# A change to a kernel

A Trainium2 kernel in raw Bass. Each change is traced through the code before it is run; then its result is given, and at the end why.

## The inputs

From the reference program:

~~~python
D_MODEL = 1024
BATCH = 1
SEQ = 512
DEPTH = 1
DEC_BATCH = 8
DEC_SEQ = 1
PAST_LEN = 256
PAGE_SIZE = 128
MIX_W = D_MODEL
GROUP_W = MIX_W // 4
POOL_W = GROUP_W
POOL_WINDOWS = (2, 4, 8, 16)
POOL_GROUP = POOL_W // len(POOL_WINDOWS)
POOL_KEEP = max(POOL_WINDOWS) - 1
RG_W = GROUP_W
RG_HEADS = 4
RG_BLOCK = RG_W // RG_HEADS
RG_CONV = 4
RG_C = 8.0
HEAD_DIM = 64
N_HEADS = GROUP_W // HEAD_DIM
N_KV = 2
GQA = N_HEADS // N_KV
CMP_BLOCK = 32
CMP_STRIDE = 16
SEL_BLOCK = 64
SEL_TOPK = 16
WINDOW = 512
Q_BLOCK = 128
SC_W = GROUP_W
SC_CONV = 3
N_GROUPS = 4
EXP_PER_GROUP = 8
N_EXPERTS = N_GROUPS * EXP_PER_GROUP
TOP_E = 2
D_EXPERT = 512
MOE_BLOCK = 128
EPS = 1e-6
SPLIT_SIZES = (POOL_W, RG_W, RG_W, N_HEADS * HEAD_DIM, 6 * N_KV * HEAD_DIM, 3 * N_HEADS, 3 * SC_W)
N_IN = sum(SPLIT_SIZES)
kernel_name = 'hymba_pool_rglru_nsa_shortconv_hmoe_step'
~~~

The reference program's inputs, by name, type and shape:

~~~text
x_prompt: float32 [1, 512, 1024]
x_sample: float32 [8, 1, 1024]
cache_nsa: float32 [1, 20, 128, 4, 2, 64]
state_win_kv: float32 [1, 8, 256, 2, 2, 64]
state_pool: float32 [1, 8, 15, 256]
state_rg_conv: float32 [1, 8, 3, 256]
state_rg_h: float32 [1, 8, 256]
state_sc_conv: float32 [1, 8, 2, 256]
page_table: int32 [8, 2]
norm_mix_g: float32 [1, 1024]
w_in: float32 [1, 1024, 2572]
pool_w: float32 [1, 4, 64, 64]
pool_scale: float32 [1, 256]
rg_conv_w: float32 [1, 4, 256]
rg_conv_b: float32 [1, 256]
rg_w_a: float32 [1, 4, 64, 64]
rg_b_a: float32 [1, 256]
rg_w_x: float32 [1, 4, 64, 64]
rg_b_x: float32 [1, 256]
rg_lambda: float32 [1, 256]
nsa_phi: float32 [1, 2, 2048, 64]
nsa_phi_b: float32 [1, 2, 64]
nsa_qk_g: float32 [1, 4, 64]
sc_conv_w: float32 [1, 3, 256]
sc_conv_b: float32 [1, 256]
mix_out_g: float32 [1, 1024]
w_out: float32 [1, 1024, 1024]
norm_ffn_g: float32 [1, 1024]
router_group_w: float32 [1, 1024, 4]
router_group_b: float32 [1, 4]
router_expert_w: float32 [1, 1024, 32]
router_expert_b: float32 [1, 32]
exp_w_gu: float32 [1, 32, 1024, 1024]
exp_w_down: float32 [1, 32, 512, 1024]
~~~

## The kernel

This version passes the check below. Parts that the changes do not touch are left out, as marked.

~~~python
import concourse.bass as bass
from concourse import mybir
from contextlib import ExitStack
F32 = mybir.dt.float32
BF16 = mybir.dt.bfloat16
I32 = mybir.dt.int32
U32 = mybir.dt.uint32
ALU = mybir.AluOpType
ACT = mybir.ActivationFunctionType
X_AXIS = mybir.AxisListType.X
D = 1024
SEQ = 512
NS = 8
T = SEQ + NS
HALF = T // 2
PAST = 256
PAGE = 128
GW = 256
HD = 64
NTILE = 5
KC = D // 128
# ... lines 22 to 24 left out
N_CMP_P = SEQ // 16
N_CMP_S = PAST // 16
N_CHUNK = N_CMP_P + NS * N_CMP_S
# ... lines 28 to 33 left out
EPS = 1e-6
# ... lines 35 to 39 left out
W_LAST = 256 + 12
NORM_STEP = 8
N_PAIR = 16
TILES = [4, 0, 1, 2, 3]
PROJ_TILES = [0, 4, 1, 2, 3]
PAGE_BUFS = 4
SAMPLES_AT = {1: (0,), 2: (1, 2), 3: (3, 4, 5), "end": (6, 7)}
ROWS = [128] * 4 + [NS]
COL = [0, 128, 256, 384, SEQ]
P_POOL_SCALE, P_CONV_W, P_CONV_B, P_BA, P_BX, P_LAM = 0, 2, 10, 12, 14, 16
P_SC_W, P_SC_B, P_OUT_G, P_PHI_B, P_QG, P_KCG, P_FFN_G, P_ROWS = 18, 24, 26, 34, 36, 37, 38, 46
def psum_jobs():
    jobs, turn = [], [0]
    def take(name, bank=None):
        if bank is None:
            bank = turn[0] % 6
            turn[0] += 1
        jobs.append((name, bank))
    def feature(g, halves=(0, 1)):
# ... lines 59 to 68 stand in the diff
        if i < 4:
            take(f"B{i}")
            take(f"C{i}")
        if i == 0:
            take("params")
            take("states")
        if last is not None:
            take(f"K{last}")
            if last < 4:
                take(f"R{last}")
        for b in SAMPLES_AT.get(i, ()):
# ... lines 80 to 85 stand in the diff
        take(f"sR{b}")
# ... lines 87 to 94 stand in the diff
    take("VT")
    take("cs")
# ... lines 97 to 99 left out
    feature("R")
# ... lines 101 to 119 left out
        for kv in range(2):
# ... lines 121 to 125 left out
        for kv in range(2):
# ... lines 127 to 155 left out
def layer_kernel(nc, a, o):
    jobs = psum_jobs()
    bank_of, turn_of, uses = {}, {}, [0] * 8
    for name, bank in jobs:
# ... lines 160 to 162 left out
    with ctx:
# ... lines 164 to 167 left out
        class Region:
            def __init__(self, name, floats):
                self.t, self.n, self.at = sb(name, [128, floats]), floats, 0
            def cut(self, floats, pattern=None, **dims):
                assert self.at + floats <= self.n, (self.at, floats, self.n)
                v = self.t[:, self.at:self.at + floats]
                self.at += floats
                return v.rearrange(pattern, **dims) if pattern else v
            def rewind(self, at=0):
                self.at = at
        reg_a = Region("reg_a", 12288)
        reg_b = Region("reg_b", 12288)
        reg_x = Region("reg_x", 5120)
        reg_h = Region("reg_h", 5120)
# ... lines 182 to 188 stand in the diff
        xn = reg_h.cut(5120, "p (t d) -> p t d", t=5)
        xnT = reg_b.cut(8 * T, "p (c t) -> p c t", c=8)
        w_slot = [reg_w.cut(2048, "p (c n) -> p c n", c=8) for _ in range(W_SLOTS)]
        w_last = reg_w.t[:, 6144:6144 + 8 * W_LAST].rearrange("p (c n) -> p c n", c=8)
        reg_h.rewind()
        rows = reg_h.cut(2560, "p (t f) -> p t f", t=5)
        win = reg_h.cut(1280, "p (t f) -> p t f", t=5)
# ... lines 196 to 209 stand in the diff
        vw_cache = reg_a.cut(2048, "p (b g f) -> p b g f", b=NS, g=2)
        smp_kT = [reg_a.cut(514, "p (r t) -> p r t", r=2) for _ in range(2)]
        reg_b.at = 6208
# ... lines 213 to 271 left out
        scale = reg_h.cut(20)
# ... lines 273 to 291 left out
        ident = small.cut(128)
        ones = small.cut(128)
# ... lines 294 to 304 left out
        params = small.cut(P_ROWS)
# ... lines 306 to 316 left out
        rt_w = small.cut(KC * 36, "p (c e) -> p c e", c=KC)
        rt_b = small.cut(36)
# ... lines 319 to 324 stand in the diff
        hrs = small.cut(40, "p (t h) -> p t h", t=5)
        gates = small.cut(60, "p (t h) -> p t h", t=5)
# ... lines 327 to 352 left out
        bank = [ctx.enter_context(nc.psum_tensor(f"bank{i}", [128, 512], F32)) for i in range(8)]
        x1_dram = nc.dram_tensor("ffn_in", [2 * T, D // 2], F32, kind="Internal").ap()
        x1_rows = x1_dram.rearrange("(t s) n -> t (s n)", s=2)
        bank_full = [sem(f"bank_full{i}") for i in range(8)]
        bank_read = [sem(f"bank_read{i}") for i in range(8)]
# ... lines 358 to 364 stand in the diff
            att_max att_pv cmp_max cmp_exp cmp_scaled yn_made yn_ss yn_rs yn_scaled sq_made nrm_made tails_made
            tails_stored x1_ss x1_asked x1_rs rtw_scaled x_reloaded yT_ready routed kc_squared yn_sq
# ... lines 367 to 373 stand in the diff
        smp_loaded = [sem(f"smp_loaded{i}") for i in range(PAGE_BUFS)]
        gu_loaded = [[sem(f"gu_loaded{i}_{part}") for part in range(GU_PARTS)] for i in range(3)]
        down_half_done = [sem("first_down_done"), S["down_done"]]
        gu_part_done = [sem(f"gu_part_done{part}") for part in range(GU_PARTS - 1)] + [S["gu_done"]]
        down_loaded = [[sem(f"down_loaded{i}_{half}") for half in range(2)] for i in range(3)]
        x_gathered = [sem(f"x_gathered{i}") for i in range(2)]
        y_scattered = [sem(f"y_scattered{i}") for i in range(2)]
        def claim(eng, job):
            if turn_of[job]:
                eng.wait_ge(bank_read[bank_of[job]], turn_of[job])
            return bank[bank_of[job]]
        def filled(ins, job):
            ins.then_inc(bank_full[bank_of[job]], 1)
        def taken(eng, job):
            eng.wait_ge(bank_full[bank_of[job]], turn_of[job] + 1)
            return bank[bank_of[job]]
        def copied(ins, job):
            ins.then_inc(bank_read[bank_of[job]], 1)
        def drained(eng, job):
            eng.wait_ge(bank_read[bank_of[job]], turn_of[job] + 1)
# ... lines 394 to 417 left out
        @block.sync
# ... lines 419 to 425 stand in the diff
                width = W_LAST if n == W_SLOTS - 1 else 256
# ... lines 427 to 434 left out
            for half in range(2):
                lo = 64 * half
                eng.dma_start(par_rows[P_PHI_B:P_PHI_B + 2, lo:lo + 64], a["nsa_phi_b"].rearrange("l c d -> (l c) d")).then_inc(S["par_loaded"], 16)
# ... lines 438 to 441 left out
            eng.dma_start(st_pool[:, :], a["state_pool"].rearrange("l b k c -> (l b k) c")).then_inc(S["states_loaded"], 16)
# ... lines 443 to 452 stand in the diff
                eng.dma_start(pool_w[lo:lo + 64, j, lo:lo + 64], a["pool_w"][0, k]).then_inc(S["blocks_loaded"], 16)
# ... lines 454 to 456 left out
            for b in range(NS):
                k = b % PAGE_BUFS
                if b >= PAGE_BUFS:
                    eng.wait_ge(bank_full[bank_of[f"sK{b - PAGE_BUFS}"]], turn_of[f"sK{b - PAGE_BUFS}"] + 1)
# ... lines 461 to 468 stand in the diff
            readers = ["A3", "A3", "B3", "C3", "FU11", "FX11"]
# ... lines 470 to 476 left out
            eng.dma_start(rt_b[:, 0:4], a["router_group_b"].rearrange("l d -> (l d)").partition_broadcast(128)).then_inc(S["rtw_loaded"], 16)
            eng.dma_start(rt_b[:, 4:36], a["router_expert_b"].rearrange("l d -> (l d)").partition_broadcast(128)).then_inc(S["rtw_loaded"], 16)
# ... lines 479 to 481 left out
            for h in range(4):
                eng.dma_start(ynsa[0:NS, 4, HD * h:HD * h + HD], smp_o2[h:32:4, :]).then_inc(S["smp_o_moved"], 16)
            eng.wait_ge(S["qk_normed"], NTILE)
            eng.dma_start(o["rows_p"].rearrange("l b (t p) c k d -> p (l b t) (c k d)", p=128), rows[:, 0:4, :]).then_inc(S["rows_stored"], 16)
            eng.dma_start(o["rows_s"].rearrange("l b t c k d -> (l b t) (c k d)"), rows[0:NS, 4, :]).then_inc(S["rows_stored"], 16)
            eng.dma_start(o["win_p"].rearrange("l b (t p) c k d -> p (l b t) (c k d)", p=128), win[:, 0:4, :]).then_inc(S["rows_stored"], 16)
            eng.dma_start(o["win_s"].rearrange("l b t c k d -> (l b) t (c k d)")[:, PAST - 1, :], win[0:NS, 4, :]).then_inc(S["rows_stored"], 16)
            eng.wait_ge(bank_full[bank_of["FB11"]], turn_of["FB11"] + 1)
            for half in range(2):
                src = a["w_out"].rearrange("l (c p) n -> p (l c) n", p=128)[:, :, 512 * half:512 * half + 512]
                eng.dma_start(w_out[half], src).then_inc(S["wout_loaded"], 16)
# ... lines 493 to 496 left out
            def load_gu(e, g, free=None, parts=range(GU_PARTS)):
                width = KC // GU_PARTS
                for part in parts:
# ... lines 500 to 502 left out
                    src = gu_dram[bass.ds(e, 1)].rearrange("e p s c n -> (e p) s c n")[:, lo // 4, lo % 4:lo % 4 + width, :]
                    eng.dma_start(gu_w[g][:, lo:lo + width, :], src).then_inc(gu_loaded[g][part], 16)
            def load_down(e, g, free=None):
                for half in range(2):
                    if free is not None:
                        eng.wait_ge(down_half_done[half], free)
                    src = down_dram[bass.ds(e, 1)].rearrange("e p s c n -> (e p) s c n")[:, half]
                    eng.dma_start(down_w[g][:, half], src).then_inc(down_loaded[g][half], 16)
# ... lines 511 to 519 left out
            eng.wait_ge(S["yn_sq"], NTILE)
# ... lines 521 to 543 left out
            eng.sem_inc(S["outputs_done"], 1)
# ... lines 545 to 548 left out
        def _(eng):
            link = chain_of(eng, "pool_chain")
            link(eng.memset(ident, 0.0))
            eng.affine_select(out=ident, in_=ident, compare_op=ALU.not_equal, fill=1.0, base=0, pattern=[[-1, 128]], channel_multiplier=1).then_inc(S["ident_made"], 1)
# ... lines 553 to 562 left out
            eng.sem_inc(S["blocks_zeroed"], 1)
# ... lines 564 to 593 left out
            eng.sem_inc(S["consts_made"], 1)
# ... lines 595 to 636 left out
            drained(eng, "params")
            eng.wait_ge(S["rtw_loaded"], 16 * 4)
            eng.tensor_tensor(rt_w, rt_w, params[:, P_FFN_G:P_FFN_G + 8].unsqueeze(2).to_broadcast([128, KC, 36]), ALU.mult).then_inc(S["rtw_scaled"], 1)
# ... lines 640 to 646 left out
            eng.wait_ge(S["ffn_in_stored"], 16 * NTILE)
            eng.wait_ge(S["x1_stored"], 16 * NTILE)
# ... lines 649 to 655 left out
            with eng.Fori(0, rounds) as r:
                n = N_EXP * r
                eng.wait_ge(S["idx_made"], r + 1)
                eng.sem_inc(S["gather_asked"], 1)
                gather(0)
                gather(1)
                for e in range(N_EXP):
                    if e + 2 < N_EXP:
                        eng.wait_ge(S["xe_turned"], n + e + 1)
                        eng.sem_inc(S["gather_asked"], 1)
                        gather(e + 2)
                    eng.wait_ge(S["y_copied"], n + e + 3)
                    eng.sem_inc(S["scatter_asked"], 1)
                    if e:
                        eng.wait_ge(y_scattered[(e - 1) % 2], 16 * N_EXP * r + 32 * ((e + 1) // 2))
                        eng.sem_inc(S["scatter_asked"], 1)
                    add_rows(e)
                for b in range(2):
                    eng.wait_ge(y_scattered[b], 16 * N_EXP * (r + 1))
                    eng.sem_inc(S["scatter_asked"], 1)
                eng.sem_inc(S["round_scattered"], 1)
        @block.scalar
# ... lines 678 to 691 stand in the diff
                    eng.wait_ge(bank_full[bank_of["xTb3"]], turn_of["xTb3"] + 1)
# ... lines 693 to 698 stand in the diff
                    copy(rows[0:NS, 4, 256:512], ps[64:64 + NS, 0:256])
# ... lines 700 to 712 stand in the diff
                if i == 4:
                    eng.wait_ge(S["params_made"], 1)
                v = ps[:, 0:4 * r].rearrange("p (g t) -> p g t", g=4)
                eng.activation(qT[:, :, c:c + r], v[:, 0:2, :], ACT.Copy, scale=qg_scaled)
# ... lines 717 to 726 stand in the diff
                    drained(eng, "K4")
                copy(smp_kT[b % 2][:, :, 256:257], kT[:, :, SEQ + b:SEQ + b + 1])
                ps = taken(eng, f"sK{b}")
                copied(copy(smp_kT[b % 2][:, :, 0:256], ps[:, :].rearrange("p (r t) -> p r t", r=2)), f"sK{b}")
            for n, i in enumerate(PROJ_TILES):
                kv_rows(n, i)
                if i == 0:
# ... lines 734 to 736 left out
                    eng.activation(sp[:, 1, :], sp[:, 0, :], ACT.Exp, scale=-1.0).then_inc(S["sp_exp"], 1)
# ... lines 738 to 743 left out
            eng.activation(gates[:, 0:4, :], gates[:, 0:4, :], ACT.Tanh, scale=0.5)
            eng.activation(gates[0:NS, 4, :], gates[0:NS, 4, :], ACT.Tanh, scale=0.5).then_inc(S["gates_tanh"], 1)
# ... lines 746 to 756 stand in the diff
                for j in range(2):
                    ps = taken(eng, f"F{g}{j}0")
# ... lines 759 to 768 left out
            eng.dma_start(o["win_s"].rearrange("l b t c k d -> (l b) t (c k d)")[:, 0:PAST - 1, :], win_state[:, 1:PAST, :]).then_inc(S["states_stored"], 16)
            features("U", u_ext, u_smp[:, :, :], POOL_KEEP)
            drained(eng, "FU11")
            eng.sem_inc(S["u_copied"], 1)
# ... lines 773 to 776 left out
            eng.sem_inc(S["f_copied"], 1)
# ... lines 778 to 793 left out
            eng.sem_inc(S["f_copied"], 1)
# ... lines 795 to 840 left out
            def square_outputs(made, tiles):
                eng.wait_ge(S["yn_made"], made)
                for i in tiles:
                    r = ROWS[i]
                    eng.activation(reg_a.t[0:r, sq_at[i]:sq_at[i] + GW], ynsa[0:r, i, :], ACT.Square, accum_out=yss[0:r, i:i + 1]).then_inc(S["yn_sq"], 1)
# ... lines 846 to 881 left out
            def square(n, half):
# ... lines 883 to 889 left out
                eng.activation(scratch, x1[0:r, i, at], ACT.Square, scale=1.0 / 32, accum_out=x1_sq[0:r, n, half:half + 1]).then_inc(S["x1_ss"], 1)
# ... lines 891 to 898 left out
            def store_rows(n):
# ... lines 900 to 902 left out
                eng.dma_start(y_rows, x1[0:r, i, :]).then_inc(S["x1_stored"], 16)
                eng.dma_start(x1_rows[COL[i]:COL[i] + r], x1[0:r, i, :]).then_inc(S["ffn_in_stored"], 16)
# ... lines 905 to 910 left out
            eng.wait_ge(S["x1_smp"], 1)
# ... lines 912 to 916 left out
            for n in range(1, NTILE):
                drained(eng, f"Y{TILES[n]}.0")
                square(n, 0)
            for n in range(1, NTILE):
                x1_turned(n, 0)
                drained(eng, f"Y{TILES[n]}.1")
# ... lines 923 to 930 left out
            eng.sem_inc(S["y_copied"], 2)
            def expert(e, n, b, reused=None):
                eng.wait_ge(S["gu_done"], n + 1)
                eng.activation(silu[b], bank[2 + b][:, 0:256], ACT.Silu, scale=slot_scale[:, 1, bass.ds(e, 1)]).then_inc(S["silu_done"], 1)
# ... lines 935 to 937 left out
                eng.activation(y_out[b], bank[6 + b][:, :], ACT.Copy, scale=slot_scale[:, 0, bass.ds(e, 1)]).then_inc(S["y_copied"], 1)
            with eng.Fori(0, rounds) as r:
                eng.wait_ge(S["round_open"], r + 1)
                eng.wait_ge(S["slot_gates_made"], r + 1)
# ... lines 942 to 947 left out
        def _(eng):
            def mm(out, lhsT, rhs, start, stop):
                return eng.matmul(out, lhsT, rhs, start=start, stop=stop, skip_group_check=True)
# ... lines 951 to 968 stand in the diff
                    for w in range(4):
                        weights = w_last if w == 3 else w_slot[w]
                        ins = mm(ps[32 * w:32 * w + NS, 0:weights.shape[2]], xnT[:, c, SEQ:T], weights[:, c, :], c == 0, c == KC - 1)
                filled(ins, "A4")
            def project(i):
                for name, slots in (("A", (0, 1)), ("B", (2,)), ("C", (3,))):
                    ps = claim(eng, f"{name}{i}")
                    for k, w in enumerate(slots):
# ... lines 977 to 983 left out
            def turn_qk(n):
                i = PROJ_TILES[n]
                r = ROWS[i]
                eng.wait_ge(S["qk_normed"], n + 1)
# ... lines 988 to 997 left out
            def sample_scores(b):
                drained(eng, f"sK{b}")
                for r, name in enumerate(("SS", "SW")):
                    ps = claim(eng, name) if b == 0 else bank[bank_of[name]]
                    ins = mm(ps[0:32, 0:257], q_masked[:, 32 * b:32 * b + 32], smp_kT[b % 2][:, r, :], b == 0, b == NS - 1)
# ... lines 1003 to 1008 left out
            def sample_keys(b):
# ... lines 1010 to 1017 stand in the diff
                    turn(ps[:, 128 * g:128 * g + 128], page_k[b % PAGE_BUFS][:, g, 256:384])
                for g in range(2):
                    ins = turn(ps[:, 256 + 128 * g:384 + 128 * g], win_k[b % PAGE_BUFS][:, g, :])
# ... lines 1021 to 1025 left out
            for n, i in enumerate(PROJ_TILES):
                if i == 4:
                    drained(eng, "xT4")
                    project_samples()
                else:
                    drained(eng, f"xTa{i}")
                    drained(eng, f"xTb{i}")
                    project(i)
                if i == 0:
                    eng.wait_ge(S["par_loaded"], 16 * PAR_DMAS)
                    filled(turn(claim(eng, "params")[:, 0:P_ROWS], par_rows), "params")
                    eng.wait_ge(S["states_loaded"], 16 * 4)
                    ps = claim(eng, "states")
                    for j in range(2):
                        turn(ps[:, 48 * j:48 * j + 48], st_rows[:, 128 * j:128 * j + 128])
                        ins = turn(ps[:, 96 + 120 * j:216 + 120 * j], st_pool[:, 128 * j:128 * j + 128])
                    filled(ins, "states")
                if n:
# ... lines 1044 to 1049 stand in the diff
            sample_scores(NS - 1)
# ... lines 1051 to 1064 stand in the diff
                for j in halves_of:
                    halves = [claim(eng, f"F{g}{j}{h}") for h in range(2)]
                    for c in range(KC):
                        w = w_slot[n % W_SLOTS][:, c, 128 * j:128 * j + 128]
                        for h in range(2):
# ... lines 1070 to 1075 stand in the diff
            features("X")
            eng.wait_ge(S["kc_made"], 1)
            ps = claim(eng, "VT")
            turn(ps[:, 0:128], kc_a[:, 0:128])
            filled(turn(ps[:, 128:256], vcT[:, 32:160]), "VT")
            ps = claim(eng, "cs")
            for b in range(NS):
                ins = mm(ps[0:32, 0:15], q_masked[:, 32 * b:32 * b + 32], kcT[:, 32 + 16 * b:47 + 16 * b], b == 0, b == NS - 1)
            filled(ins, "cs")
            ps2 = [claim(eng, f"cp{kv}") for kv in range(2)]
# ... lines 1086 to 1092 left out
            eng.wait_ge(S["gates_raw"], 1)
# ... lines 1094 to 1104 left out
            eng.wait_ge(S["vcache_loaded"], 16 * (2 * NS + 2))
# ... lines 1106 to 1158 left out
            def values(n):
# ... lines 1160 to 1166 left out
                src = (rows, 384) if br == 0 else (win, 128)
# ... lines 1168 to 1217 left out
            def turn_x1(n, k):
                i = TILES[n]
                r = ROWS[i]
                if i == 4:
                    eng.wait_ge(S["x1_smp"], 1)
# ... lines 1223 to 1264 left out
            for n in range(1, NTILE):
                drained(eng, f"NT{TILES[n]}")
# ... lines 1267 to 1282 left out
            def slot_table(made):
                eng.wait_ge(S["in_slot_made"], made)
                for m_ in range(10):
                    ins = mm(bank[0][:, 0:64], in_slot[:, m_ // 2, m_ % 2, :], ids[:, m_ // 2, m_ % 2].rearrange("p f e -> p (f e)"), m_ == 0, m_ == 9)
                ins.then_inc(S["table_made"], 1)
            def gate_table():
                eng.wait_ge(S["gates_made"], 1)
                for m_ in range(10):
                    ins = mm(bank[0][:, 64:256], in_slot[:, m_ // 2, m_ % 2, :], scale_ids[:, m_ // 2, m_ % 2].rearrange("p f e -> p (f e)"), m_ == 0, m_ == 9)
# ... lines 1292 to 1298 stand in the diff
                ins.then_inc(S["xe_turned"], 1)
            for b in range(8):
# ... lines 1301 to 1340 left out
                    expert(N_EXP * r + e, e % 2, g, 16 * USES[g] * r + 16 * (e // 3) + 16, 256 * r + 16 * ((e + 1) // 2) + 16 if e + 1 < N_EXP else None)
        @block.vector
# ... lines 1343 to 1360 stand in the diff
                drained(eng, "params")
                eng.wait_ge(S["consts_made"], 1)
                ts(half_b, params[:, P_BA:P_BA + 4], 0.5, None, ALU.mult)
                lam = params[:, P_LAM:P_LAM + 2]
                ts(sp[:, 1, :], lam, -1.0, None, ALU.mult)
                link(ts(qg_scaled, params[:, P_QG:P_QG + 1], HD ** -0.5, None, ALU.mult))
                tt(sp[:, 0, :], lam, sp[:, 1, :], ALU.max).then_inc(S["sp_exp_asked"], 1)
                for k, win_len in enumerate((2, 4, 8, 16)):
# ... lines 1369 to 1388 left out
                eng.sem_inc(S["params_made"], 1)
            eng.wait_ge(S["kg_loaded"], 16)
            for n, i in enumerate(PROJ_TILES):
# ... lines 1392 to 1394 left out
                if i < 4:
                    drained(eng, f"C{i}")
                drained(eng, f"A{i}")
# ... lines 1398 to 1401 left out
                ts(hss[0:r, i, :], hss[0:r, i, :], 1.0 / HD, EPS, ALU.mult, ALU.add).then_inc(S["hss_made"], 1)
                eng.wait_ge(S["hrs_made"], n + 1)
# ... lines 1404 to 1409 left out
                ins.then_inc(S["qk_normed"], 1)
                if n == 0:
                    parameters()
                if n == 2:
                    drained(eng, "K4")
                    for kv in range(2):
                        lo = 64 * kv
                        for g in range(2):
                            first = 2 * kv + g
# ... lines 1419 to 1436 stand in the diff
            link(eng.reciprocal(kc_sq, kc_sq))
            link(stt(kcT, kcT, params[:, P_KCG:P_KCG + 1], kc_sq, ALU.mult, ALU.mult))
            eng.tensor_copy(kc_a[:, 0:128].rearrange("p (h c) -> p h c", h=4), vcT[:, 0:32].unsqueeze(1).to_broadcast([128, 4, 32])).then_inc(S["kc_made"], 1)
# ... lines 1440 to 1460 left out
            tt(cmp_s, cmp_s, cmp_mx.unsqueeze(2).to_broadcast([128, 16, 32]), ALU.subtract).then_inc(S["cmp_max"], 1)
# ... lines 1462 to 1486 left out
            tt(cmp_s, cmp_s, cmp_w.unsqueeze(2).to_broadcast([128, 16, 32]), ALU.mult).then_inc(S["cmp_scaled"], 1)
# ... lines 1488 to 1490 left out
            eng.sem_inc(S["u_copied"], 1)
# ... lines 1492 to 1501 left out
            eng.sem_inc(S["smp_o_made"], 1)
# ... lines 1503 to 1519 left out
            eng.sem_inc(S["pool_pad"], 1)
            eng.wait_ge(S["f_copied"], 1)
            xc, u, a_, sq = m[1], m[4], m[2], m[0]
            def conv(j, out, ext, new, keep, w_at, b_at, old_at):
                taps = keep + 1
                w = [params[:, w_at + 2 * k + j:w_at + 2 * k + j + 1] for k in range(taps)]
                bias = params[:, b_at + j:b_at + j + 1]
# ... lines 1527 to 1529 left out
                for k in range(1, taps):
                    stt(out[:, j, 0:SEQ], ext[:, j, k:k + SEQ], w[k], out[:, j, 0:SEQ], ALU.mult, ALU.add)
                    src = old[:, :, k] if k < keep else new[:, j, :]
                    link(stt(out[:, j, SEQ:T], src, w[k], out[:, j, SEQ:T], ALU.mult, ALU.add))
            def short_conv(j):
# ... lines 1535 to 1541 left out
                if j == 1:
                    eng.sem_inc(S["sc_z"], 1)
# ... lines 1544 to 1546 left out
            eng.sem_inc(S["conv_made"], 1)
# ... lines 1548 to 1563 left out
            eng.sem_inc(S["h_made"], 1)
            drained(eng, "FR11")
            link(tt(yT[:, 2:4, :], h, g_buf, ALU.mult))
            eng.sem_inc(S["h_made"], 1)
# ... lines 1568 to 1574 left out
            eng.sem_inc(S["sc_b"], 1)
# ... lines 1576 to 1599 left out
            for step in range(N_PAIR + 3):
# ... lines 1601 to 1616 left out
                if step == NORM_STEP + 4:
                    eng.wait_ge(S["nrm_made"], 3)
                    for g, first in ((0, 0), (1, 2), (2, 6)):
                        rs = m[4 + g // 2][:, g % 2, :]
                        for j in range(2):
                            gain = params[:, P_OUT_G + first + j:P_OUT_G + first + j + 1]
# ... lines 1623 to 1626 left out
                if step == N_PAIR - 2:
                    eng.wait_ge(S["smp_o_moved"], 16 * 4)
                    eng.sem_inc(S["yn_made"], 2)
                if step == N_PAIR:
                    eng.wait_ge(S["yn_sq"], 4)
                    ts(yss[0:NS, 4:5], yss[0:NS, 4:5], 1.0 / GW, EPS, ALU.mult, ALU.add)
                    ts(yss[:, 0:3], yss[:, 0:3], 1.0 / GW, EPS, ALU.mult, ALU.add).then_inc(S["yn_ss"], 1)
# ... lines 1634 to 1638 left out
            eng.sem_inc(S["yn_made"], 1)
            eng.wait_ge(S["yn_sq"], NTILE)
            ts(yss[:, 3:4], yss[:, 3:4], 1.0 / GW, EPS, ALU.mult, ALU.add).then_inc(S["yn_ss"], 1)
# ... lines 1642 to 1655 left out
            def ask_rstd(n):
                r = ROWS[TILES[n]]
                eng.wait_ge(S["x1_ss"], 6 + n if n else 2)
                ts(sumsq[0:r, n:n + 1], x1_sq[0:r, n, 0:1], x1_sq[0:r, n, 1:2], EPS, ALU.add, ALU.add).then_inc(S["x1_asked"], 1)
# ... lines 1660 to 1721 left out
            def find_slots(at, g):
                lo, m_ = g[0], len(g)
                tt(in_slot[:, lo:lo + m_].rearrange("p t k s -> p (t k) s"), cap_iota.unsqueeze(1).to_broadcast([128, 2 * m_, 2 * CAP]),
                   at[:, lo:lo + m_].rearrange("p t k -> p (t k)").unsqueeze(2).to_broadcast([128, 2 * m_, 2 * CAP]), ALU.is_equal).then_inc(S["in_slot_made"], 1)
            drained(eng, "Y4.0")
            tt(x1[0:NS, 4, :], x1[0:NS, 4, :], y_smp, ALU.add).then_inc(S["x1_smp"], 1)
# ... lines 1728 to 1751 left out
            def rows_of_slots(rows_at, made, steps):
# ... lines 1753 to 1756 left out
                stt(slot_v[:, 0], tile, 128.0, slot_no, ALU.mult, ALU.add).then_inc(S["idx_steps"], 1)
# ... lines 1758 to 1762 left out
                stt(slot_no, slot_v[:, 0], 2.0, slot_no, ALU.mult, ALU.add).then_inc(S["idx_steps"], 1)
# ... lines 1764 to 1777 left out
            eng.sem_inc(S["idx_made"], 1)
# ... lines 1779 to 1796 left out
            ins.then_inc(S["gates_made"], 1)
            rounds = eng.value_load(n_rounds[0:1, 0:1], min_val=1, max_val=ROUNDS)
            eng.sem_inc(S["round_open"], 1)
            def copy_xe(n, b):
                eng.wait_ge(S["xe_turned"], n + 1)
                tt(xe[b], bank[1][:, :].rearrange("p (c s n) -> p c s n", c=4, s=2), gain_x.rearrange("p s c -> p c s").unsqueeze(3).to_broadcast([128, 4, 2, CAP]), ALU.mult).then_inc(S["xe_made"], 1)
# ... lines 1803 to 1809 left out
            with eng.Fori(0, rounds) as r:
                n = N_EXP * r
                copy_xe(n, 0)
                eng.wait_ge(S["gates_tabled"], r + 1)
                eng.tensor_reduce(slot_scale, bank[0][:, 64:256].rearrange("p (x f e) -> p x e f", x=2, f=3), X_AXIS, ALU.add).then_inc(S["slot_gates_made"], 1)
# ... lines 1815 to 1825 left out
                eng.sem_inc(S["round_open"], 1)
# ... lines 1827 to 1839 left out
    arrays, ins, outs = {}, {}, {}
# ... lines 1841 to 1843 left out
        ins[name] = nc.dram_tensor(f"in_{name}", arr.shape, mybir.dt.from_np(arr.dtype), kind="ExternalInput").ap()
# ... lines 1845 to 1849 left out
~~~

## The check

Each version is built for the chip and then run in the instruction-level simulator with its race detector on. The run must end, and the outputs must be finite and agree with the reference within bounds. A version can fail by a data race, a semaphore race, a deadlock, NaN or inf, wrong values, a read of memory that it has not written, or a refusal by the build. The simulator fills memory that was never written with NaN and refuses most reads of bytes that still belong to an earlier tile.

## Change 1, to the kernel above

~~~diff
--- before.py
+++ after.py
@@ -59,10 +59,11 @@
         for j in halves:
             take(f"F{g}{j}0")
             take(f"F{g}{j}1")
-    take("xT4")
+    take("gain")
     for i in range(4):
         take(f"xTa{i}")
         take(f"xTb{i}")
+    take("xT4")
     last = None
     for i in PROJ_TILES:
         take(f"A{i}")
@@ -80,6 +81,7 @@
             take(f"sR{b}")
             take(f"sK{b}")
         last = i
+    take("RS")
     take("K3")
     take("R3")
     for b in SAMPLES_AT["end"]:
@@ -87,8 +89,8 @@
         take(f"sK{b}")
     take("SS", 6)
     take("SW", 7)
-    for n in ("CK0", "CK1", "CV0", "CV1"):
-        take(n)
+    take("CK")
+    take("CV")
     feature("U")
     take("CN")
     feature("X")
@@ -182,7 +184,7 @@
         reg_y = Region("reg_y", 4352)
         reg_w = Region("reg_w", 8288)
         reg_q = Region("reg_q", 2080)
-        small = Region("small", 2399)
+        small = Region("small", 2407)
         gu_w = [r.t[:, 0:8192].rearrange("p (c n) -> p c n", c=8) for r in (reg_a, reg_b, reg_w)]
         down_w = [r.t[:, at:at + 4096].rearrange("p (s c n) -> p s c n", s=2, c=2) for r, at in ((reg_a, 8192), (reg_b, 8192), (reg_h, 0))]
         x_in = reg_x.cut(5120, "p (t d) -> p t d", t=5)
@@ -196,14 +198,16 @@
         ynsa = reg_h.cut(1280, "p (t f) -> p t f", t=5)
         qT = reg_q.cut(2 * T, "p (g t) -> p g t", g=2)
         kT = reg_q.cut(2 * T, "p (r t) -> p r t", r=2)
-        raw = reg_x.t[:, :].rearrange("p (c t) -> p c t", c=2)
-        gain_mix = reg_y.cut(D)
+        raw = reg_x.t[:, :].rearrange("p (c k t) -> p c k t", c=2, k=2)
+        gain_rows = reg_y.cut(128)[0:KC]
+        root_diag = reg_y.cut(512, "p (t n) -> p t n", t=4)
         par_rows = reg_y.cut(128)[0:P_ROWS]
         st_rows = reg_y.cut(GW)[0:48]
         st_pool = reg_y.cut(GW)[0:120]
         qn_buf = [reg_b.t[:, 4160 + 512 * k:4672 + 512 * k] for k in range(2)]
         sq_buf = [reg_b.t[:, 5184 + 512 * k:5696 + 512 * k] for k in range(2)]
-        phi = reg_a.cut(4096, "p (c j h n) -> p c j h n", c=2, j=16, h=2)
+        phi = reg_a.cut(2048, "p (c j h n) -> p c j h n", c=2, j=8, h=2)
+        reg_a.at = 4096
         page_k = [reg_a.cut(768, "p (g f) -> p g f", g=2) for _ in range(PAGE_BUFS // 2)]
         win_k = [reg_a.cut(256, "p (g f) -> p g f", g=2) for _ in range(PAGE_BUFS // 2)]
         vs_cache = reg_a.cut(2048, "p (b g f) -> p b g f", b=NS, g=2)
@@ -319,6 +323,7 @@
         kg = small.cut(128, "p (r d) -> p r d", r=2)
         sumsq = small.cut(8)
         x1_sq = small.cut(10, "p (t h) -> p t h", t=5)
+        gain_col = small.cut(KC)
         gain_x = small.cut(8, "p (s c) -> p s c", s=2)
         rstd = small.cut(8)
         hss = small.cut(40, "p (t h) -> p t h", t=5)
@@ -358,7 +363,7 @@
         names = """par_loaded gain_loaded gainf_loaded states_loaded blocks_loaded phi_loaded pages_loaded
             kg_loaded wout_loaded rtw_loaded
             vcache_loaded consts_made vector_chain pool_chain
-            xsq_done rstd_asked rstd_made xn_made hss_made hrs_made qk_normed gates_tanh gates_raw
+            xsq_done rstd_asked rstd_made xn_made root_spread hss_made hrs_made qk_normed gates_tanh gates_raw
             rows_stored states_stored params_made sp_exp_asked sp_exp sample_scores q_masked_made
             kc_copied kc_sum kc_made smax_made sp_scaled smp_o_made smp_o_moved
             u_copied pool_pad pool_d f_copied conv_made rg_t2 rg_sqrt h_made sc_z sc_b
@@ -367,7 +372,7 @@
             rt_d rt_exp mask_made rounds_made
             xe_turned xe_made gu_done silu_done hid_made xt_turned hT_made down_done y_copied
             ffn_in_stored in_slot_made table_made idx_steps idx_made next_at scatter_asked gather_asked round_scattered round_open
-            gates_made gates_tabled xe_arrived slot_gates_made x1_stored outputs_done ident_made blocks_zeroed x1_smp""".split()
+            gates_made gates_tabled slot_gates_made x1_stored outputs_done ident_made blocks_zeroed x1_smp""".split()
         S = {n: sem(n) for n in names}
         x_loaded = [sem(f"x_loaded{i}") for i in range(NTILE)]
         w_loaded = [sem(f"w_loaded{i}") for i in range(W_SLOTS)]
@@ -419,7 +424,7 @@
         def _(sp_eng):
             eng = sp_eng
             eng.dma_start(x_in[0:NS, 4, :], xs_dram).then_inc(x_loaded[4], 16)
-            eng.dma_start(gain_mix, a["norm_mix_g"].rearrange("l d -> (l d)").partition_broadcast(128)).then_inc(S["gain_loaded"], 16)
+            eng.dma_start(gain_rows, a["norm_mix_g"].rearrange("l (c p) -> (l c) p", p=128)).then_inc(S["gain_loaded"], 16)
             for i in range(4):
                 eng.dma_start(x_in[:, i, :], x_dram[:, i, :]).then_inc(x_loaded[i], 16)
             for n, off in enumerate(W_CHUNKS[:W_SLOTS]):
@@ -443,10 +448,10 @@
             eng.dma_start(kg[:, :, :], a["nsa_qk_g"].rearrange("l r d -> (l r) d")[2:4].partition_broadcast(128)).then_inc(S["kg_loaded"], 16)
             eng.dma_start(pages[:, :], a["page_table"].rearrange("b n -> (b n)").unsqueeze(0)).then_inc(S["pages_loaded"], 16)
             for c in range(2):
-                for kv in range(2):
+                for odd in range(2):
                     for half in range(2):
-                        src = a["nsa_phi"].rearrange("l c (h j d) n -> d (l c h) j n", h=2, d=HD)[:, 2 * c + half]
-                        eng.dma_start(phi[64 * kv:64 * kv + 64, c, :, kv ^ half, :], src).then_inc(S["phi_loaded"], 16)
+                        src = a["nsa_phi"][0, c].rearrange("(h j o d) n -> h o d j n", h=2, o=2, d=HD)[half, odd]
+                        eng.dma_start(phi[64 * odd:64 * odd + 64, c, :, half, :], src).then_inc(S["phi_loaded"], 16)
             eng.wait_ge(S["blocks_zeroed"], 1)
             for k in range(4):
                 lo, j = 64 * (k % 2), k // 2
@@ -461,8 +466,9 @@
                 for g in range(2):
                     page = eng.value_load(pages[0:1, 2 * b + g:2 * b + g + 1], min_val=0, max_val=cache.shape[0] // PAGE - 1)
                     rows_of_page = cache[bass.ds(page * PAGE, PAGE)]
-                    eng.dma_start(page_k[k][:, g, :], rows_of_page[:, 0:384]).then_inc(smp_loaded[k], 16)
-                    eng.dma_start(vs_cache[:, b, g, :], rows_of_page[:, 384:512]).then_inc(S["vcache_loaded"], 16)
+                    pairs = rows_of_page.rearrange("(m o) f -> m o f", o=2)
+                    eng.dma_start(page_k[k][64 * g:64 * g + 64, :, :], pairs[:, :, 0:384]).then_inc(smp_loaded[k], 16)
+                    eng.dma_start(vs_cache[64 * g:64 * g + 64, b, :, :], pairs[:, :, 384:512]).then_inc(S["vcache_loaded"], 16)
                 eng.dma_start(win_k[k][:, :, :], win_state[b].rearrange("(g p) f -> p g f", p=128)[:, :, 0:128]).then_inc(smp_loaded[k], 16)
             eng.dma_start(vw_cache[:, :, 0, :], win_state[:, 0:128, 128:256].rearrange("b p f -> p b f")).then_inc(S["vcache_loaded"], 16)
             eng.dma_start(vw_cache[:, :, 1, :], win_state[:, 128:256, 128:256].rearrange("b p f -> p b f")).then_inc(S["vcache_loaded"], 16)
@@ -678,14 +684,17 @@
         def _(eng):
             def copy(out, in_):
                 return eng.activation(out, in_, ACT.Copy)
-            for i in TILES:
+            def square_tile(i):
                 eng.wait_ge(x_loaded[i], 16)
                 eng.activation(xn[0:ROWS[i], i, :], x_in[0:ROWS[i], i, :], ACT.Square, accum_out=sumsq[0:ROWS[i], i:i + 1]).then_inc(S["xsq_done"], 1)
-            ps = taken(eng, "xT4")
-            copied(copy(xnT[:, :, SEQ:T], ps[:, 0:64].rearrange("p (c t) -> p c t", c=8)), "xT4")
+            square_tile(4)
+            drained(eng, "gain")
             for i in range(4):
                 ps = taken(eng, f"xTa{i}")
-                copied(copy(xnT[:, 0:4, COL[i]:COL[i] + 128], ps[:, :].rearrange("p (c t) -> p c t", c=4)), f"xTa{i}")
+                for c in range(4):
+                    ins = eng.activation(xnT[:, c, COL[i]:COL[i] + 128], ps[:, 128 * c:128 * c + 128], ACT.Copy, scale=gain_col[:, c:c + 1])
+                copied(ins, f"xTa{i}")
+                square_tile(i)
             def kv_rows(n, i):
                 r = ROWS[i]
                 if n == 0:
@@ -693,6 +702,8 @@
                 if n >= 2:
                     eng.wait_ge(bank_full[bank_of[f"K{PROJ_TILES[n - 2]}"]], turn_of[f"K{PROJ_TILES[n - 2]}"] + 1)
                 ps = taken(eng, f"A{i}")
+                eng.wait_ge(S["rstd_made"], NTILE)
+                root = rstd[0:r, i:i + 1]
                 if i == 4:
                     copy(qn_buf[n % 2][0:NS, 0:256], ps[0:NS, 0:256])
                     copy(rows[0:NS, 4, 0:256], ps[32:32 + NS, 0:256])
@@ -700,13 +711,13 @@
                     copy(gates[0:NS, 4, :], ps[96:96 + NS, 256:W_LAST])
                     copied(copy(win[0:NS, 4, :], ps[96:96 + NS, 0:256]), "A4")
                     return
-                copy(qn_buf[n % 2][0:r, 0:256], ps[0:r, 0:256])
-                copied(copy(rows[0:r, i, 0:256], ps[0:r, 256:512]), f"A{i}")
+                eng.activation(qn_buf[n % 2][0:r, 0:256], ps[0:r, 0:256], ACT.Copy, scale=root)
+                copied(eng.activation(rows[0:r, i, 0:256], ps[0:r, 256:512], ACT.Copy, scale=root), f"A{i}")
                 ps = taken(eng, f"B{i}")
-                copied(copy(rows[0:r, i, 256:512], ps[0:r, 0:256]), f"B{i}")
+                copied(eng.activation(rows[0:r, i, 256:512], ps[0:r, 0:256], ACT.Copy, scale=root), f"B{i}")
                 ps = taken(eng, f"C{i}")
-                copy(gates[0:r, i, :], ps[0:r, 256:W_LAST])
-                copied(copy(win[0:r, i, :], ps[0:r, 0:256]), f"C{i}")
+                eng.activation(gates[0:r, i, :], ps[0:r, 256:W_LAST], ACT.Copy, scale=root)
+                copied(eng.activation(win[0:r, i, :], ps[0:r, 0:256], ACT.Copy, scale=root), f"C{i}")
             def feature_qk(i):
                 r, c = ROWS[i], COL[i]
                 ps = taken(eng, f"K{i}")
@@ -717,10 +728,15 @@
                 copied(copy(kT[:, :, c:c + r], v[:, 2:4, :]), f"K{i}")
                 if i < 4:
                     ps = taken(eng, f"R{i}")
-                    copied(copy(raw[:, :, c:c + r], ps[:, 0:256].rearrange("p (g t) -> p g t", g=2)), f"R{i}")
+                    for kv in range(2):
+                        by_pair = ps[64 * kv:64 * kv + 64, 0:256].rearrange("p (c t o) -> p c t o", c=2, o=2)
+                        for odd in range(2):
+                            ins = copy(raw[64 * odd:64 * odd + 64, :, kv, c // 2:c // 2 + 64], by_pair[:, :, :, odd])
+                    copied(ins, f"R{i}")
             def sample_keys(b):
                 ps = taken(eng, f"sR{b}")
-                copied(copy(raw[:, :, SEQ + PAST * b:SEQ + PAST * (b + 1)], ps[:, :].rearrange("p (c t) -> p c t", c=2)), f"sR{b}")
+                first = (SEQ + PAST * b) // 2
+                copied(copy(raw[:, :, :, first:first + 128], ps[:, :].rearrange("p (c k t) -> p c k t", c=2, k=2)), f"sR{b}")
                 if b >= 2:
                     eng.wait_ge(S["sample_scores"], b - 1)
                 if b == 0:
@@ -746,11 +762,12 @@
             for b in SAMPLES_AT["end"]:
                 sample_keys(b)
             for comp, (name, out) in enumerate((("CK", kc_a), ("CV", vcT))):
+                ps = taken(eng, name)
                 for kv in range(2):
                     lo = 64 * kv
                     other = 64 - lo
-                    ps = taken(eng, f"{name}{kv}")
-                    eng.activation(out[lo:lo + 64, 0:N_CHUNK - 1], ps[other:other + 64, 1:N_CHUNK], ACT.Identity, bias=params[lo:lo + 64, P_PHI_B + comp:P_PHI_B + comp + 1]).then_inc(S["kc_copied"], 1)
+                    first = N_CHUNK * kv + 1 - kv
+                    eng.activation(out[lo:lo + 64, 0:N_CHUNK - 1], ps[other:other + 64, first:first + N_CHUNK - 1], ACT.Identity, bias=params[lo:lo + 64, P_PHI_B + comp:P_PHI_B + comp + 1]).then_inc(S["kc_copied"], 1)
             eng.wait_ge(S["kc_sum"], 1)
             eng.activation(kc_sq, kcT, ACT.Square).then_inc(S["kc_squared"], 1)
             def features(g, out_p, out_s, pad, func=ACT.Copy):
@@ -951,18 +968,20 @@
             def turn(out, in_):
                 return eng.transpose(out, in_, ident[0:in_.shape[0], 0:in_.shape[0]])
             eng.wait_ge(S["ident_made"], 1)
+            eng.wait_ge(S["gain_loaded"], 16)
+            filled(turn(claim(eng, "gain")[:, 0:KC], gain_rows), "gain")
+            for i in range(4):
+                eng.wait_ge(x_loaded[i], 16)
+                for k, name in enumerate(("xTa", "xTb")):
+                    ps = claim(eng, f"{name}{i}")
+                    for c in range(4):
+                        ins = turn(ps[:, 128 * c:128 * c + 128], x_in[:, i, 512 * k + 128 * c:512 * k + 128 * c + 128])
+                    filled(ins, f"{name}{i}")
             eng.wait_ge(S["xn_made"], 1)
             ps = claim(eng, "xT4")
             for c in range(KC):
                 ins = turn(ps[:, 8 * c:8 * c + 8], xn[0:NS, 4, 128 * c:128 * c + 128])
             filled(ins, "xT4")
-            for i in range(4):
-                eng.wait_ge(S["xn_made"], i + 2)
-                for k, name in enumerate(("xTa", "xTb")):
-                    ps = claim(eng, f"{name}{i}")
-                    for c in range(4):
-                        ins = turn(ps[:, 128 * c:128 * c + 128], xn[:, i, 512 * k + 128 * c:512 * k + 128 * c + 128])
-                    filled(ins, f"{name}{i}")
             def project_samples():
                 ps = claim(eng, "A4")
                 for c in range(KC):
@@ -1010,8 +1029,10 @@
                 eng.wait_ge(smp_loaded[b % PAGE_BUFS], 48 * (b // PAGE_BUFS + 1))
                 ps = claim(eng, f"sR{b}")
                 for c in range(2):
-                    for g in range(2):
-                        ins = turn(ps[:, 256 * c + 128 * g:256 * c + 128 * g + 128], page_k[b % PAGE_BUFS][:, g, 128 * c:128 * c + 128])
+                    for kv in range(2):
+                        at = 128 * c + 64 * kv
+                        for odd in range(2):
+                            ins = mm(ps[64 * odd:64 * odd + 64, 2 * at:2 * at + 128], page_k[b % PAGE_BUFS][:, odd, at:at + 64], ident, True, True)
                 filled(ins, f"sR{b}")
                 ps = claim(eng, f"sK{b}")
                 for g in range(2):
@@ -1044,6 +1065,11 @@
                     turn_qk(n - 1)
                 for b in SAMPLES_AT.get(i, ()):
                     sample_keys(b)
+            eng.wait_ge(S["root_spread"], 1)
+            ps = claim(eng, "RS")
+            for i in range(4):
+                ins = mm(ps[:, 128 * i:128 * i + 128], ones, root_diag[:, i, :], True, True)
+            filled(ins, "RS")
             turn_qk(4)
             for b in SAMPLES_AT["end"]:
                 sample_keys(b)
@@ -1051,14 +1077,11 @@
             eng.wait_ge(S["phi_loaded"], 16 * 8)
             drained(eng, f"sR{NS - 1}")
             for comp, name in enumerate(("CK", "CV")):
-                ps2 = [claim(eng, f"{name}{kv}") for kv in range(2)]
-                for j in range(16):
-                    for kv in range(2):
-                        lo = 64 * kv
-                        src = raw[lo:lo + 64, comp, :].rearrange("p (n s) -> p n s", s=16)[:, :, j]
-                        ins = mm(ps2[kv][:, 0:N_CHUNK], phi[lo:lo + 64, comp, j].rearrange("p h n -> p (h n)"), src, j == 0, j == 15)
-                        if j == 15:
-                            filled(ins, f"{name}{kv}")
+                ps = claim(eng, name)
+                for j in range(8):
+                    src = raw[:, comp].rearrange("p k (n s) -> p k n s", s=8)[:, :, :, j]
+                    ins = mm(ps[:, 0:2 * N_CHUNK].rearrange("p (k n) -> p k n", k=2), phi[:, comp, j].rearrange("p h n -> p (h n)"), src, j == 0, j == 7)
+                filled(ins, name)
             def features(g, halves_of=(0, 1)):
                 n = 4 + "UXRZCB".index(g)
                 eng.wait_ge(w_loaded[n % W_SLOTS], 16 * (n // W_SLOTS + 1))
@@ -1070,6 +1093,7 @@
                             ins = mm(halves[h][:, 0:HALF], w, xnT[:, c, HALF * h:HALF * (h + 1)], c == 0, c == KC - 1)
                             if c == KC - 1:
                                 filled(ins, f"F{g}{j}{h}")
+            drained(eng, "RS")
             features("U")
             eng.wait_ge(S["kc_squared"], 1)
             filled(mm(claim(eng, "CN")[:, 0:N_CHUNK], block_ones, kc_sq, True, True), "CN")
@@ -1292,7 +1316,7 @@
                 ins.then_inc(S["gates_tabled"], 1)
             def turn_tokens(b, gathered):
                 eng.wait_ge(x_gathered[b], gathered)
-                eng.sem_inc(S["xe_arrived"], 1)
+                eng.sem_inc(S["gather_asked"], 1)
                 by_channel = xe_rows[b].rearrange("n (p c) -> n c p", c=4)
                 for c in range(4):
                     ins = turn(bank[1][:, 128 * c:128 * c + 128], by_channel[:, c, :])
@@ -1343,18 +1367,27 @@
         def _(eng):
             link = chain_of(eng, "vector_chain")
             tt, ts, stt = eng.tensor_tensor, eng.tensor_scalar, eng.scalar_tensor_tensor
-            eng.wait_ge(S["gain_loaded"], 16)
-            for n, i in enumerate(TILES):
-                r = ROWS[i]
+            def ask_root(n):
+                r = ROWS[TILES[n]]
                 eng.wait_ge(S["xsq_done"], n + 1)
-                ts(sumsq[0:r, i:i + 1], sumsq[0:r, i:i + 1], 1.0 / D, EPS, ALU.mult, ALU.add).then_inc(S["rstd_asked"], 1)
-            for n, i in enumerate(TILES):
-                r = ROWS[i]
-                eng.wait_ge(S["rstd_made"], n + 1)
-                stt(xn[0:r, i, :], x_in[0:r, i, :], rstd[0:r, i:i + 1], gain_mix[0:r, :], ALU.mult, ALU.mult).then_inc(S["xn_made"], 1)
+                ts(sumsq[0:r, TILES[n]:TILES[n] + 1], sumsq[0:r, TILES[n]:TILES[n] + 1], 1.0 / D, EPS, ALU.mult, ALU.add).then_inc(S["rstd_asked"], 1)
+            ps = taken(eng, "gain")
+            copied(eng.tensor_copy(gain_col, ps[:, 0:KC]), "gain")
+            ask_root(0)
+            drained(eng, "gain")
             for i in range(4):
                 ps = taken(eng, f"xTb{i}")
-                copied(eng.tensor_copy(xnT[:, 4:8, COL[i]:COL[i] + 128], ps[:, :].rearrange("p (c t) -> p c t", c=4)), f"xTb{i}")
+                copied(tt(xnT[:, 4:8, COL[i]:COL[i] + 128], ps[:, :].rearrange("p (c t) -> p c t", c=4), gain_col[:, 4:8].unsqueeze(2).to_broadcast([128, 4, 128]), ALU.mult), f"xTb{i}")
+                ask_root(i + 1)
+                if i == 1:
+                    eng.wait_ge(S["rstd_made"], 1)
+                    ts(xn[0:NS, 4, :], x_in[0:NS, 4, :], rstd[0:NS, 4:5], None, ALU.mult).then_inc(S["xn_made"], 1)
+            ps = taken(eng, "xT4")
+            copied(tt(xnT[:, :, SEQ:T], ps[:, 0:64].rearrange("p (c t) -> p c t", c=8), gain_col.unsqueeze(2).to_broadcast([128, KC, NS]), ALU.mult), "xT4")
+            eng.wait_ge(S["rstd_made"], NTILE)
+            for i in range(4):
+                ins = ts(root_diag[:, i, :], ident, rstd[:, i:i + 1], None, ALU.mult)
+            ins.then_inc(S["root_spread"], 1)
             def parameters():
                 ps = taken(eng, "params")
                 copied(eng.tensor_copy(params, ps[:, 0:P_ROWS]), "params")
@@ -1419,18 +1452,21 @@
                             dst = q_masked[lo:lo + 64, first:first + 36 * (NS - 1) + 1:36]
                             ins = eng.tensor_copy(dst, qT[lo:lo + 64, g, SEQ:T])
                     ins.then_inc(S["q_masked_made"], 1)
+            ps = taken(eng, "RS")
+            copied(tt(xnT[:, :, 0:SEQ], xnT[:, :, 0:SEQ], ps[:, :].unsqueeze(1).to_broadcast([128, KC, SEQ]), ALU.mult), "RS")
             eng.wait_ge(S["gates_tanh"], 1)
             ts(gates[0:NS, 4, :], gates[0:NS, 4, :], 0.5, 0.5, ALU.mult, ALU.add)
             ts(gates[:, 0:4, :], gates[:, 0:4, :], 0.5, 0.5, ALU.mult, ALU.add).then_inc(S["gates_raw"], 1)
             eng.memset(kcT[:, N_CHUNK - 1:N_CHUNK], 0.0)
             eng.memset(vcT[:, N_CHUNK - 1:N_CHUNK], 0.0)
             for comp, (name, first, out) in enumerate((("CK", kc_a, kcT), ("CV", vcT, vcT))):
+                eng.wait_ge(S["kc_copied"], 2 * comp + 2)
+                ps = taken(eng, name)
                 for kv in range(2):
-                    lo = 64 * kv
-                    eng.wait_ge(S["kc_copied"], 2 * comp + kv + 1)
-                    ps = taken(eng, f"{name}{kv}")
-                    copied(tt(out[lo:lo + 64, 0:N_CHUNK - 1], first[lo:lo + 64, 0:N_CHUNK - 1], ps[lo:lo + 64, 0:N_CHUNK - 1], ALU.add), f"{name}{kv}")
-                    drained(eng, f"{name}{kv}")
+                    lo, at = 64 * kv, (N_CHUNK + 1) * kv
+                    ins = tt(out[lo:lo + 64, 0:N_CHUNK - 1], first[lo:lo + 64, 0:N_CHUNK - 1], ps[lo:lo + 64, at:at + N_CHUNK - 1], ALU.add)
+                copied(ins, name)
+                drained(eng, name)
                 if comp == 0:
                     eng.sem_inc(S["kc_sum"], 1)
             drained(eng, "CN")
~~~

### Trace

1. Hunks in order.
- `psum_jobs`: adds "gain" first, moves "xT4" after "xTb3", adds "RS", merges CK0/1 and CV0/1 into "CK", "CV".
- `small` 2399 to 2407; `gain_col` takes 8.
- `raw` becomes (c, k, t) = (2, 2, 1280). `reg_y` holds `gain_rows`, `root_diag`. `phi` halves, `reg_a.at = 4096`.
- Names: `root_spread` added, `xe_arrived` removed.
- Sync: new gain, phi and paired page loads.
- Scalar: `square_tile`, scaled xTa copies, `root` scale, new `raw` copies, CK/CV reads.
- Tensor: gain transpose, transposes of `x_in`, sR matmuls, RS, CK/CV, `gather_asked` increment.
- Vector: `gain_col`, `ask_root`, xT4 copy, `root_diag`, RS scaling, CK/CV adds.

2. Banks. gain 0, xTa0 1, xTb0 2, xTa1 3, xTb1 4, xTa2 5, xTb2 0, xTa3 1, xTb3 2, xT4 3, A0 4, B0 5, C0 0, params 1, states 2, A4 3. Each job has one `copied`: gain, xTb, xT4, RS, CK, CV on vector; xTa, R, sR on scalar. Scalar reads CK first and signals `kc_copied`; vector waits for `2 * comp + 2`, so the two engines never share the bank at once.

3. Can the start deadlock? `rstd_made` comes from lines left out; it is taken to follow `rstd_asked` in TILES order. Scalar: square 4, `drained gain`, xTa0, square 0, and so on to square 3. `xsq_done` counts 1 to 5 for tiles 4,0,1,2,3, matching `ask_root(n)`. Vector waits `rstd_made >= 1` after `ask_root(2)`, which needs square 1, which needs only xTa1. Tensor claims xTb2 after gain is read, xTa3 after xTa0, xTb3 after xTb0, then waits `xn_made`, then xT4 after xTa1. No cycle forms.

4. `gain_col` is written by the copy carrying `copied(…, "gain")`; scalar and vector both run `drained(eng, "gain")` before reading. `xn[0:NS, 4]` is written by square 4, then by vector after `rstd_made >= 1`, which descends from `xsq_done`. Vector's read of `x_in` tile 4 follows `x_loaded[4]` through the same chain.

5. `x_in` against `raw`, both in `reg_x`. The first `raw` write is the R0 copy, after `turn_qk(0)`, after `qk_normed`. All `x_in` transposes precede it on tensor, squares precede it on scalar with completion seen through `rstd_made >= NTILE`, and vector's read completed before xT4. `xn` aliases `rows`: `kv_rows(0)` keeps the wait on `bank_full["xTb3"]`, but the last `xn` reader is now xT4. `taken A0` implies A0's matmuls completed, and the Trainium skill's page "PSUM — Partial Sum Buffer" states that matmuls start and complete in program order, so xT4 is done. Scalar's own squares into `xn` are covered by the new `rstd_made` wait.

6. RS scaling writes `xnT[:, :, 0:SEQ]` in place. Does it follow its readers and writers? RS is filled after `project(3)` on tensor; each `project(i)` followed `drained` of xTa and xTb. So `taken RS` closes both. `features("U")` follows `drained(eng, "RS")`. Vector reaches RS after its loop; tensor issues RS before `turn_qk(4)` and needs only `root_spread`, incremented early. RS's bank: after A4 at turn 15, A1 16, B1 17, C1 18, K4 19, sR0 20, sK0 21, A2–C2 22–24, K1, R1, four sample jobs to 30, A3–C3 31–33, K2 34, R2 35, six sample jobs to 41. K0 and R0 were omitted there: they are taken at i = 4, shifting all later turns by 2, so RS is turn 44, bank 2, after sR3 at turn 38. Scalar copies sR3 inside its loop; the `sample_scores` values it needs there are produced by tensor, by left-out lines of unchanged order. K3, R3, sR6, sK6, sR7 take banks 3,4,5,0,1; sK7 returns to bank 2 and waits for vector's RS copy, which needs only `qk_normed` work already done.

7. `root_diag` lies at `reg_y` 128:640, inside the old `gain_mix` span; `reg_y` use shrinks from 1664 to 1280. Later users of `reg_y` are left out; the RS read happens before any features job. `ones` is made in left-out lines, and the printed lines show no wait by tensor on `consts_made`; vector's `parameters()` waits for it before `qk_normed` 2, which tensor waits for in `turn_qk(1)` before RS. `ident` read by vector: `taken gain` follows tensor's `ident_made` wait. RS value: `ones.T @ diag(rstd)` puts `rstd[token]` in every partition of column token, as needed.

8. Does `rstd` get overwritten while scalar uses it? Later writers belong to the x1 stage, far downstream. Tile 4 is normalised before xT4 and is copied unscaled; RS covers only 0:SEQ, so samples are scaled once.

9. `raw` layout. R holds partition (kv, d), columns (c, token). The copy puts parity `odd` on partitions 64·odd, kv in k, pair index `c // 2 + t`: tile 3 writes 192:256. Samples start at 256 + 128b and end at 1280. A partition shift of 64 on scalar also occurs in the CK read. Pages: partition 64g + m is pair m of page g, so the pair index runs 0..127. sR matmul: lhsT [128, 64], rhs `ident`, output 64 partitions at 64·odd, columns 2·at = 256c + 128kv, matching "p (c k t)". Each has start true; the page "PSUM — Partial Sum Buffer" says the first flag clears bits and not data, and nothing accumulates here. All 128×512 words are written. DMA counts stay 3 per sample (48) and 2·NS + 2.

10. Token order of sK and `vs_cache`. sK column 128·o + m is now token 2m + o; `vs_cache[m, b, o]` holds the same token. The probability transposes in left-out lines take columns 128g onto partitions, so keys and values stay paired. With 257 keys there are 5 selection blocks against SEL_TOPK 16, so all are selected and order does not matter; any mask is in left-out lines.

11. phi. Row index is h·1024 + j·128 + o·64 + d, total 2048: token 16h + 2j + o. `phi[o·64 + d, c, j, h, n]` contracts against pair 8n + j. Output partitions are now (h, n), columns (kv, chunk), 320 ≤ 512. Needed: h0 at chunk n plus h1 at chunk n+1.
- kv 0: scalar reads partitions 64:128 (h1), first = 1; vector reads 0:64 (h0), at = 0. Correct.
- kv 1: scalar reads 0:64 (h0), first = 160; vector reads 64:128 (h1), at = 161, ending at 320. Correct.
`drained sR7` covers `raw`; R3's copy precedes it on scalar, `feature_qk` and then end samples, kept from before.

12. `gather_asked` now also gets tensor's increments. Does a wait count it? The printed lines show only `sem_inc` placed after waits; no `wait_ge` on it is printed, and none on `xe_arrived`, whose removal no hunk had to repair, so `xe_arrived` had no waiter. A waiter on `gather_asked` in left-out lines cannot be excluded. Two engines incrementing with no waiter leaves no ambiguous wait.

13. Build. Vector ops have at most one PSUM input each. The strided 3-D moving operand is read from `reg_x`, and the 3-D PSUM output stays in one bank. Outputs at partition 64 match a legal column tile.

14. Weighing. No printed line shows a certain fault. The riskiest new access is the in-place scaling of `xnT`, closed by `taken(eng, "RS")` and `drained(eng, "RS")`. The open risk is a semaphore race on `gather_asked`, then a build refusal. The forecast is a pass.

Verdict before the run: it passes the check (chance of passing: 66 in 100).

### Result

The version passed the check. It also gave the right result on a Trainium2 chip.

## Why change 1 passed

A near version failed with a data race:

~~~text
PsumBankConflict: PSUM bank conflict (core 0): DVE READ(bank3) and the earlier Activation READ(bank3) both use PSUM bank 3, partitions 0-31, and nothing orders them: the earlier instruction is Activation instruction #102 and engine DVE is only synchronized with Activation instructions through #101.
Prior Instruction I-1814 : ACT Activation out=[dt.float32@reg_b_set+794866:[[12288, 64], [1, 159]]] in=[dt.float32@bank3_set+160:[[512, 64], [1, 159]], dt.float32@small_set+155026:[[2407, 64], [1, 1]], 1, 0] func=ActivationFunctionType.Identity  update:S[kc_copied]++1
[cut]
~~~

From that version to this one:

~~~diff
--- before.py
+++ after.py
@@ -1461,8 +1461,8 @@
             eng.memset(vcT[:, N_CHUNK - 1:N_CHUNK], 0.0)
             for comp, (name, first, out) in enumerate((("CK", kc_a, kcT), ("CV", vcT, vcT))):
+                eng.wait_ge(S["kc_copied"], 2 * comp + 2)
                 ps = taken(eng, name)
                 for kv in range(2):
                     lo, at = 64 * kv, (N_CHUNK + 1) * kv
-                    eng.wait_ge(S["kc_copied"], 2 * comp + kv + 1)
                     ins = tt(out[lo:lo + 64, 0:N_CHUNK - 1], first[lo:lo + 64, 0:N_CHUNK - 1], ps[lo:lo + 64, at:at + N_CHUNK - 1], ALU.add)
                 copied(ins, name)
~~~

The tightest place is the merged "CK"/"CV" job. With one bank per kv before the change, the wait `2 * comp + kv + 1` was enough: vector read a bank after scalar's only read of it. Now both kv halves share one bank and cross. Scalar reads partitions 64:128 for kv 0 and 0:64 for kv 1; vector reads 0:64 for kv 0 and 64:128 for kv 1.

The rule is in the Trainium skill's page "PSUM — Partial Sum Buffer": two engines on one bank and 32-partition quadrant at once collide, read against read included, even at disjoint columns.

`eng.wait_ge(S["kc_copied"], 2 * comp + 2)`, placed before `taken(eng, name)`, holds vector until both scalar reads complete: value 2 for CK, 4 for CV.

The near version waited for 1 before its first add. The message names I-1814, which reads `bank3_set+160`, 64 partitions by 159 columns, and updates `kc_copied`: the kv 1 read, `first` = 160 + 1 − 1 = 160, on partitions 0:64. DVE was synchronized through Activation #101 and I-1814 is #102, so the vector reader is the kv 0 add on partitions 0:64, the only add there that waited for a count of 1. Bank 3 is CK's turn 51. The near version on a chip: not run.

The trace in hindsight. Step 2 decided it: vector waits for `2 * comp + 2`, so scalar and vector never share the merged bank.

Step 5 is not false in "squares precede it on scalar with completion seen through `rstd_made >= NTILE`", but the printed lines do not show it, since the `rstd_made` producer is left out. Step 6 first numbered "A1 16"; A1 is turn 18, every turn of that first count from A1 through 41 is 2 too low, and its correction, RS at turn 44, bank 2, holds on recount.

Steps 3, 5, 7, 10 and 12 rested on left-out lines. The simulator result settles the `gather_asked` semaphore doubt and the build doubt of step 13; the chip run supports the token pairing of step 10.

To carry over. When a change merges several PSUM jobs into one bank that both ScalarE and VectorE read, list the quadrants each engine reads per trip and check that the second engine's wait counts every read of the first on those quadrants, since reads collide with reads even at disjoint columns.
